# A change to a kernel

A Trainium2 kernel in raw Bass. Each change is traced through the code before it is run; then its result is given, and at the end why.

## The inputs

From the reference program:

~~~python
D_MODEL = 1024
BATCH = 1
SEQ = 256
DEPTH = 2
HEAD_DIM = 64
D_FF = 2816
MACARON_WEIGHT = 0.5
NORM_EPS = 1e-6
QBLK = 128
GATHER_QBLK = 16
NEG_INF = -1e30
FORCE_SCORE = 1e9
REL_BUCKETS = 32
REL_MAX_DIST = 1024
A_SLOT = 0
C_SLOT = 8
D_SLOT = 16
REL_SLOTS = 24
A_HEADS = 8
A_KV_HEADS = 2
A_WINDOW = 128
B_HEADS = 8
MLA_Q_RANK = 256
MLA_KV_RANK = 128
MLA_NOPE = 64
MLA_ROPE = 32
MLA_V = 64
ROPE_THETA = 10000.0
C_HEADS = 8
C_KV_HEADS = 2
CMP_BLOCK = 32
CMP_STRIDE = 16
CMP_HIDDEN = 256
SEL_BLOCK = 64
SEL_TOPK = 8
NSA_WINDOW = 256
D_HEADS = 8
MOBA_BLOCK = 256
MOBA_TOPK = 3
AB_COLS = (A_HEADS * HEAD_DIM, A_KV_HEADS * HEAD_DIM, A_KV_HEADS * HEAD_DIM, MLA_Q_RANK, MLA_KV_RANK, MLA_ROPE)
CD_COLS = (C_HEADS * HEAD_DIM,) + (C_KV_HEADS * HEAD_DIM,) * 6 + (3 * C_HEADS,) + (D_HEADS * HEAD_DIM,) * 3
AB_OUT = A_HEADS * HEAD_DIM + B_HEADS * MLA_V
CD_OUT = C_HEADS * HEAD_DIM + D_HEADS * HEAD_DIM
kernel_name = 'hybrid_swa_mla_nsa_moba_macaron'
def setup_inputs(seed: int = 0) -> dict:
    key = jax.random.key(seed)
    keys = iter(jax.random.split(key, 64))
    def normal(shape, scale):
        return scale * jax.random.normal(next(keys), shape, jnp.float32)
    def dense(fan_in, fan_out):
        return normal((fan_in, fan_out), fan_in ** -0.5)
    def gain(n):
        return 1.0 + normal((n,), 0.05)
    def add_ffn(d, prefix):
        d[prefix + '_pre'] = gain(D_MODEL)
        d[prefix + '_post'] = gain(D_MODEL)
        d[prefix + '_wg'] = dense(D_MODEL, D_FF)
        d[prefix + '_wu'] = dense(D_MODEL, D_FF)
        d[prefix + '_wd'] = dense(D_FF, D_MODEL)
    d = {}
    d['x'] = normal((BATCH, SEQ, D_MODEL), 1.0)
    d['rel_bias_table'] = normal((REL_BUCKETS, REL_SLOTS), 0.3)
    add_ffn(d, 'l0_ffn1')
    d['l0_mix_pre'] = gain(D_MODEL)
    d['l0_mix_post'] = gain(D_MODEL)
    d['l0_w_in'] = dense(D_MODEL, sum(AB_COLS))
    d['l0_sinks'] = normal((A_HEADS,), 0.5)
    d['l0_mla_q_norm'] = gain(MLA_Q_RANK)
    d['l0_mla_w_uq'] = dense(MLA_Q_RANK, B_HEADS * (MLA_NOPE + MLA_ROPE))
    d['l0_mla_kv_norm'] = gain(MLA_KV_RANK)
    d['l0_mla_w_ukv'] = dense(MLA_KV_RANK, B_HEADS * (MLA_NOPE + MLA_V))
    d['l0_w_out'] = dense(AB_OUT, D_MODEL)
    add_ffn(d, 'l0_ffn2')
    add_ffn(d, 'l1_ffn1')
    d['l1_mix_pre'] = gain(D_MODEL)
    d['l1_mix_post'] = gain(D_MODEL)
    d['l1_w_in'] = dense(D_MODEL, sum(CD_COLS))
    d['l1_nsa_pe_k'] = normal((CMP_BLOCK, HEAD_DIM), 0.3)
    d['l1_nsa_pe_v'] = normal((CMP_BLOCK, HEAD_DIM), 0.3)
    d['l1_nsa_wk1'] = dense(CMP_BLOCK * HEAD_DIM, CMP_HIDDEN)
    d['l1_nsa_wk2'] = dense(CMP_HIDDEN, HEAD_DIM)
    d['l1_nsa_wv1'] = dense(CMP_BLOCK * HEAD_DIM, CMP_HIDDEN)
    d['l1_nsa_wv2'] = dense(CMP_HIDDEN, HEAD_DIM)
    d['l1_w_out'] = dense(CD_OUT, D_MODEL)
    add_ffn(d, 'l1_ffn2')
    return d
def setup_inputs(seed=0):
    import zlib
    import numpy as np
    out = dict(_drawn_inputs(seed))
    spreads = {}
    factors = {'l0_sinks': 7.022,
     'l0_ffn2_post': 3.419,
     'l1_ffn1_post': 3.712,
     'l1_nsa_pe_k': 5.097,
     'l1_ffn2_pre': 2.966,
     'l1_ffn2_post': 4.397,
     'l1_mix_post': 3.24}
    for name, (base, spread) in spreads.items():
        noise = np.random.default_rng([zlib.crc32(name.encode()), seed]).standard_normal(out[name].shape)
        drawn = base * np.exp(spread * noise) if base else spread * noise
        out[name] = jnp.asarray(drawn.astype(out[name].dtype))
    for name, factor in factors.items():
        out[name] = (out[name] * factor).astype(out[name].dtype)
    return out
~~~

## The kernel

This version passes the check below. Parts that the changes do not touch are left out, as marked.

~~~python
import math
from contextlib import ExitStack
import numpy as np
import concourse.bass as bass
from concourse import mybir
F32 = mybir.dt.float32
F32R = mybir.dt.float32r
ALU = mybir.AluOpType
ACT = mybir.ActivationFunctionType
AX = mybir.AxisListType.X
P = 128
PART = P // 2
SEQ = 256
TILES = SEQ // P
D = 1024
# ... lines 16 to 20 left out
HEADS = 8
# ... lines 22 to 24 left out
CMP_BLOCK, CMP_STRIDE, CMP_HID = 32, 16, 256
NCMP = (SEQ - CMP_BLOCK) // CMP_STRIDE + 1
CPAD = 16
# ... lines 28 to 37 left out
FC = FB // P
PEEL = 3
MAIN = KD * 512
DOWN = FC * D
# ... lines 42 to 53 left out
def trunk(nc, a, out):
# ... lines 55 to 77 left out
    def first_start(n, i):
        return sum(FIRST_PIECES[n][:i])
    def first_count(n, i):
        if i in WITH_MAIN[n]:
            return True, 2 * n + WITH_MAIN[n].index(i) + 1
        return False, sum(len(sizes) - 2 for sizes in FIRST_PIECES[:n]) + sum(j not in WITH_MAIN[n] for j in range(i)) + 1
    job_counts = [("ka", 1), ("lat", 3), ("qa", 2), ("kvk", 1), ("ks", 1), ("kvv", 1), ("qc", 2),
                  ("kw", 1), ("qd", 2), ("kd", 2)]
    job_base, n = {}, 0
    for name, k in job_counts:
        job_base[name] = n
        n += k
    XT_GROUPS = ((0,), (1, 2), (3, 4), (5, 6, 7))
    TURNS = {name: i for i, name in enumerate(("norm1", "out0", "norm2", "norm3", "norm4", "out1", "norm5"))}
    proj_base = {"w_in0": 0, "w_in1": 2 * len(MIX0_BLOCKS)}
    rstd_base, n = {}, 0
    for name, k in [("pre0", 2), ("post0", 2), ("pre1", 2), ("lat", 4), ("post1", 2), ("pre2", 2), ("post2", 2),
                    ("pre3", 2), ("post3", 2), ("pre4", 2), ("post4", 2), ("pre5", 2), ("post5", 2)]:
        rstd_base[name] = n
        n += k
    n_rstd = n
    ss_of, n = {}, 0
    for name, r in rstd_base.items():
        for i in range(4 if name == "lat" else 2):
            ss_of[r + i] = n
            n += 2 if name.startswith("post") else 1
    n_ss = n
    OUT = {"w_in0": [4, 8, 10], "up": [12, 16], "w_in1": [20, 22, 28, 30, 32, 34]}
    ATT = {"swa": 0, "mla": 1, "slc": 2, "win": 3, "moba": 4}
    UNITS = TILES * HEADS
    LAST_BASE = 2 * UNITS
    LAST_STEPS = ([(("slc", 0, hh), ("win", 0, hh)) for hh in range(HEADS)] + [(("slc", 1, hh),) for hh in range(HEADS)] +
                  [((name, t, hh),) for hh in range(HEADS) for name, t in (("win", 1), ("moba", 0))] +
                  [(("moba", 1, hh),) for hh in range(HEADS)])
    ALL_STEPS = LAST_BASE + len(LAST_STEPS)
    OUT_AT = {("swa", 0): 1, ("swa", 1): 2, ("mla", 0): 3, ("mla", 1): 4, ("cmp", 0): 5, ("cmp", 1): 6, ("slc", 0): 7,
              ("win", 0): 8, ("slc", 1): 9, ("win", 1): 10, ("moba", 0): 11, ("moba", 1): 12}
    HEAD_BANK = {("swa", 0): 6, ("swa", 1): 7, ("mla", 0): 6, ("mla", 1): 7, ("cmp", 0): 6, ("cmp", 1): 7, ("slc", 0): 6,
                 ("win", 0): 7, ("slc", 1): 1, ("win", 1): 7, ("moba", 0): 6, ("moba", 1): 1}
    FREED_BY = {("mla", 0): ("swa", 0), ("mla", 1): ("swa", 1), ("slc", 0): ("cmp", 0), ("win", 0): ("cmp", 1),
                ("win", 1): ("win", 0), ("moba", 0): ("slc", 0), ("moba", 1): ("slc", 1)}
    LAG_T, LAG_V = 3, 5
    AHEAD = {"swa": 4, "slc": 5}
    with ExitStack() as ctx:
        def sb(name, shape, dt=F32):
            return ctx.enter_context(nc.sbuf_tensor(name, shape, dt))
        def sem(name):
            return ctx.enter_context(nc.semaphore(name))
        ps = ctx.enter_context(nc.psum_tensor("ps", [P, 8, 512], F32))
        with nc.sbuf_tensor("lead", [P, 2 * HEADS * SEQ + MAIN], F32) as lead:
            pass
        bias = sb("bias", [P, 2 * HEADS, SEQ])
        raw = sb("raw", [P, 2, MAIN])
        w_hi = sb("w_hi", [P, 2, MAIN], F32R)
        w_lo = sb("w_lo", [P, 2, MAIN], F32R)
        with nc.sbuf_tensor("mix_k", [P, 2 * DOWN], F32R) as mix_k:
            pass
        raw_down = sb("raw_down", [P, DOWN])
        down_hi = sb("down_hi", [P, DOWN], F32R)
        down_lo = sb("down_lo", [P, DOWN], F32R)
        x = sb("x", [P, TILES, D])
        with nc.sbuf_tensor("moba_k", [P, TILES, D], F32R) as moba_k:
            pass
        xn = sb("xn", [P, TILES, D])
        xt_hi = sb("xt_hi", [P, KD, SEQ], F32R)
        xt_lo = sb("xt_lo", [P, KD, SEQ], F32R)
        gpost = sb("gpost", [P, D])
        h = sb("h", [P, TILES, FB])
        ht_hi = sb("ht_hi", [P, FC, SEQ], F32R)
        ht_lo = sb("ht_lo", [P, FC, SEQ], F32R)
        with nc.sbuf_tensor("end_hi", [P, DOWN], F32R) as end_hi, nc.sbuf_tensor("end_lo", [P, DOWN], F32R) as end_lo, \
                nc.sbuf_tensor("end_ht", [P, 2, FC, SEQ], F32R) as end_ht:
            pass
        heads = sb("heads", [P, 2 * DOWN])
        logit = sb("logit", [P, 3, SEQ])
        probt = sb("probt", [P, 3, SEQ])
        ident = sb("ident", [P, P])
        causal = sb("causal", [P, SEQ])
        cmp_off = sb("cmp_off", [P, TILES, CPAD])
        cmp_ok = sb("cmp_ok", [P, TILES, CPAD])
        small = sb("small", [P, S_COLS])
        half = sb("half", [P, 1])
        spare = sb("spare", [P, 1])
        sumsq = sb("sumsq", [P, n_ss])
        meansq = sb("meansq", [P, n_rstd])
        rstd = sb("rstd", [P, n_rstd])
        low = sb("low", [P, len(ATT) * UNITS])
        total = sb("total", [P, len(ATT) * UNITS])
        share = sb("share", [P, len(ATT) * UNITS])
        cmp_low = sb("cmp_low", [P, TILES, HEADS])
        cmp_sum = sb("cmp_sum", [P, TILES, HEADS])
        neg_sinks = sb("neg_sinks", [P, HEADS])
        sink_exp = sb("sink_exp", [P, UNITS])
        gate = sb("gate", [P, TILES, 3 * HEADS])
        hid = sb("hid", [P, 2, 2 * NCMP])
        rows_dram = nc.dram_tensor("bias_rows", [SLOTS, ROW], F32, kind="Internal").ap()
        qk = heads[:, 0:10 * SEQ].rearrange("p (s c) -> p s c", s=10)
        val = heads[:, 10 * SEQ:14 * SEQ].rearrange("p (t c) -> p t c", t=TILES)
        val2 = heads[:, 14 * SEQ:16 * SEQ].rearrange("p (t a c) -> p t a c", t=TILES, a=2)
        raw_end = xn[:, :, :].rearrange("p t c -> p (t c)")
        end_ht_hi, end_ht_lo = end_ht[:, 0, :, :], end_ht[:, 1, :, :]
        gcol = small[:, 0:G_COLS]
        w2v = small[:, S_W2V:S_W2K].rearrange("p (k d) -> p k d", k=2)
        w2k = small[:, S_W2K:S_ROPE].rearrange("p (k a d) -> p k a d", k=2, a=2)
        rope_cs = small[:, S_ROPE:S_SINKS].rearrange("p (t c) -> p t c", t=TILES)
        sinks = small[:, S_SINKS:S_COLS]
        zeros = nc.const_aps.tensor(0.0, (P, P), F32)
        first = lead[:, 2 * HEADS * SEQ + MAIN - KD - KD * (SEQ + 512):]
        first_gain = first[:, 0:KD]
        first_chunks = first[:, KD:].rearrange("p (k c) -> p k c", k=KD)
        first_xt = first_chunks[:, :, 0:SEQ]
        stage = xn
        bias_rows = logit[0:SLOTS, :, :].rearrange("p t c -> p (t c)")[:, 0:ROW]
        attn = raw_down[:, :].rearrange("p (t c) -> p t c", t=TILES)
        latent = val2[:, :, :, :].rearrange("p t a c -> p t (a c)")[:, :, 0:MLA_KV + ROPE]
        stack_q = end_hi[:, :].rearrange("p (s c) -> p s c", s=HEADS)
        stack_k = end_lo[:, 0:4 * SEQ].rearrange("p (low g c) -> p low g c", low=2, g=2)
        mla_qt = bias[:, HEADS:2 * HEADS, :]
        mla_kt = qk
        lat_hi = down_hi[:, 0:3 * SEQ].rearrange("p (k t) -> p k t", k=3)
        lat_lo = down_lo[:, 0:3 * SEQ].rearrange("p (k t) -> p k t", k=3)
        hid_rows = gpost[:, 0:512].rearrange("p (a b j c) -> p a b j c", a=2, b=2, j=4)
        mix_q = end_hi[:, :].rearrange("p (s c) -> p s c", s=HEADS)
        sel_keys = mix_k[:, 0:DOWN].rearrange("p (low c) -> p low c", low=2)[:, :, 512:1024]\
            .rearrange("p low (g c) -> p low g c", g=2)
        win_keys = mix_k[:, DOWN:DOWN + 4 * SEQ].rearrange("p (low g c) -> p low g c", low=2, g=2)
        def both_keys(low_part, g, width):
            sel, win = sel_keys[:, low_part, g, 0:width], win_keys[:, low_part, g, 0:width]
            return bass.AP(tensor=sel.tensor, offset=sel.offset,
                           ap=[list(sel.ap[0]), [win.offset - sel.offset, 2], list(sel.ap[1])])
        moba_q = down_lo[:, :].rearrange("p (s c) -> p s c", s=HEADS)
        def moba_slots(i, par):
            lows = (down_hi[:, 1024 + 512 * par:1536 + 512 * par].rearrange("p (k c) -> p k c", k=2) if i == 0 else
                    (ht_hi, ht_lo)[par][:, :, :])
            return (moba_q[:, 4 * par + 2 * i:4 * par + 2 * i + 2, :],
                    moba_k[:, par, 512 * i:512 * i + 512].rearrange("p (k c) -> p k c", k=2), lows)
        def moba_keys(hh):
            _, hi, lo = moba_slots(hh // 4, hh % 2)
            return hi[:, hh % 4 // 2, :], lo[:, hh % 4 // 2, :]
        kcmp = end_ht[:, 0, 0, 0:4 * CPAD].rearrange("p (g low c) -> p g low c", g=2, low=2)
        kcmp_zero = end_ht[:, 0, 0, 0:4 * CPAD].bitcast(F32)
        hid_cols = probt[:, 0:2, :].rearrange("p a b -> p (a b)").rearrange("p (a b j c) -> p a b j c", a=2, b=2, j=4)
        mla_q = xn[:, :, 0:HEADS * MLA_K].rearrange("p t (h c) -> p t h c", h=HEADS)
        zk = logit[:, :, :].rearrange("p a b -> p (a b)")[:, 0:480].rearrange("p (m g c) -> p m g c", m=16, g=2)
        zv = heads[:, 8 * SEQ:8 * SEQ + 480].rearrange("p (m g c) -> p m g c", m=16, g=2)
        vcmp = h[:, :, :].rearrange("p g (a d) -> p g a d", a=4)
        branches = [flat.rearrange("p (h d) -> p h d", h=HEADS)
                    for flat in (h[:, :, :].rearrange("p t c -> p (t c)"), heads[:, 8 * SEQ:10 * SEQ])]
        hid_weights = bias[:, :, :].rearrange("p s c -> p (s c)").rearrange("p (m c) -> p m c", c=CMP_HID)
        def bias_of_slot(slot, keys):
            first = bias[:, slot, keys - 1:keys]
            return bass.AP(tensor=first.tensor, offset=first.offset, ap=[list(first.ap[0]), [-1, keys]])
        def latent_unit(u):
            return ATT["mla"] * UNITS <= u < (ATT["mla"] + 1) * UNITS
        def parts_of(u):
            if u < LAST_BASE:
                return ((("swa", "mla")[u // UNITS], u % UNITS // HEADS, u % HEADS),)
            return LAST_STEPS[u - LAST_BASE]
        def width_of(u):
            return sum(P * (t + 1) for _, t, _ in parts_of(u))
        def cols_of(u):
            at = 0
            for name, t, hh in parts_of(u):
                yield name, t, hh, slice(at, at + P * (t + 1)), column(name, t, hh)
                at += P * (t + 1)
        def column(name, t, hh):
            return UNITS * ATT[name] + HEADS * t + hh
        def units_by(u):
            return sum(len(parts_of(v)) for v in range(u + 1))
        def last_step(name, t):
            return max(u for u in range(ALL_STEPS) if (name, t, HEADS - 1) in parts_of(u))
        def own_bank(u):
            if u < UNITS * ATT["mla"]:
                return u % 6
            if latent_unit(u):
                return (1, 3, 4, 5, 2, 0)[(u - UNITS * ATT["mla"]) % 6]
            return (4, 5, 2, 0, 3)[(u - LAST_BASE) % 5]
        def score_bank(u):
            return ps[:, own_bank(u), SEQ:2 * SEQ]
# ... lines 257 to 263 stand in the diff
        def copied(u):
            mine = copied_by_act(u)
            return (pt_by_act if mine else pt_copied), sum(copied_by_act(v) == mine for v in range(u + 1))
# ... lines 267 to 273 stand in the diff
        first_hi, first_lo = sem("first_hi"), sem("first_lo")
        gate_landed, gate_hi = sem("gate_landed"), sem("gate_hi")
        small_landed, rows_landed = sem("small_landed"), sem("rows_landed")
        main_landed = [sem("main_landed0"), sem("main_landed1")]
        late_landed = [sem("late_landed0"), sem("late_landed1")]
        down_landed, end_landed = sem("down_landed"), sem("end_landed")
        gpost_landed = sem("gpost_landed")
        rows_stored, first_bias_landed, bias_landed = sem("rows_stored"), sem("first_bias_landed"), sem("bias_landed")
        main_hi, main_lo = sem("main_hi"), sem("main_lo")
        d_hi, d_lo = sem("d_hi"), sem("d_lo")
        end_ready, end_h, end_l = sem("end_ready"), sem("end_h"), sem("end_l")
        const_step, table_loaded = sem("const_step"), sem("table_loaded")
        ss_ready, ms_ready, rstd_ready = sem("ss_ready"), sem("ms_ready"), sem("rstd_ready")
        y_ready = sem("y_ready")
        y_scaled, x_new = sem("y_scaled"), sem("x_new")
        xt_ready, xt_h, xt_done = sem("xt_ready"), sem("xt_h"), sem("xt_done")
        t_ready, t_hi, t_done = sem("t_ready"), sem("t_hi"), sem("t_done")
        gu_ready, silu_done, h_ready = sem("gu_ready"), sem("silu_done"), sem("h_ready")
        ht_ready, ht_h, ht_l = sem("ht_ready"), sem("ht_h"), sem("ht_l")
        down_used = sem("down_used")
        rows_step = sem("rows_step")
        proj_ready, proj_out = sem("proj_ready"), sem("proj_out")
        up_ready, up_q_out, kv_out = sem("up_ready"), sem("up_q_out"), sem("kv_out")
        mla_turned, mla_q_done, mla_q_by_act = sem("mla_turned"), sem("mla_q_done"), sem("mla_q_by_act")
        lat_scaled, rope_turned, rope_out, rope_spread = sem("lat_scaled"), sem("rope_turned"), sem("rope_out"), sem("rope_spread")
        rope_step = sem("rope_step")
        scores_ready, logits_ready, probs_ready = sem("scores_ready"), sem("logits_ready"), sem("probs_ready")
        pt_ready, pt_copied, pt_by_act = sem("pt_ready"), sem("pt_copied"), sem("pt_by_act")
        pv_ready, head_out, share_step = sem("pv_ready"), sem("head_out"), sem("share_step")
        branch_added = sem("branch_added")
        sink_added, sink_done = sem("sink_added"), sem("sink_done")
        hid_landed = sem("hid_landed")
        hid_ready, hid_done, hid_turned = sem("hid_ready"), sem("hid_done"), sem("hid_turned")
        hid_summed, hid_low = sem("hid_summed"), sem("hid_low")
        hid_spread, hid_zero = sem("hid_spread"), sem("hid_zero")
        cmp_kv_ready, cmp_kv_done, vcmp_zero = sem("cmp_kv_ready"), sem("cmp_kv_done"), sem("vcmp_zero")
        cmp_s_ready, cmp_step, cmp_e, cmp_p_ready = sem("cmp_s_ready"), sem("cmp_step"), sem("cmp_e"), sem("cmp_p_ready")
        stack_hi, keys_doubled = sem("stack_hi"), sem("keys_doubled")
        mix_hi, mix_doubled, kcmp_hi = sem("mix_hi"), sem("mix_doubled"), sem("kcmp_hi")
        moba_hi, moba_doubled, moba_zeroed = sem("moba_hi"), sem("moba_doubled"), sem("moba_zeroed")
        neg_sinks_ready = sem("neg_sinks_ready")
        cmp_t_ready, cmp_t_done, cmp_o_ready = sem("cmp_t_ready"), sem("cmp_t_done"), sem("cmp_o_ready")
        gate_exp, gate_done = sem("gate_exp"), sem("gate_done")
        stored = sem("stored")
        block = ctx.enter_context(nc.Block())
        scale_a = -HEAD ** -0.5
        N_CONST = 9
        ROPE_K, ROPE_Q = 6, 18
        def main_view(buf, n, k, width):
            return buf[:, n % 2, k * 512:k * 512 + width]
        def wait_block_used(eng, n, g=lambda c, k: c):
            if n < 0:
                return
            s = next(s for s in reversed(STAGES) if first_block[s] <= n)
            m = n - first_block[s]
            if s in FFNS:
                eng.wait_ge(gu_ready, g(2 * (FFNS.index(s) * FBLOCKS + m + 1), 2))
            elif s == "l0_mix":
                if m < len(MIX0_BLOCKS):
                    eng.wait_ge(proj_ready, 2 * (m + 1))
                elif m == len(MIX0_BLOCKS):
                    eng.wait_ge(up_ready, 8)
# ... lines 336 to 427 left out
        def _(sp):
# ... lines 429 to 443 left out
            def load_constants():
                sp.dma_start(bias_rows, a["bias_rows"]).then_inc(rows_landed, 16)
                sp.dma_start(small[:, :], a["small"]).then_inc(small_landed, 16)
                sp.dma_start(gpost[:, :], bass.AP(tensor=a[f"{STAGES[0]}_post"].tensor, offset=0, ap=[[0, P], [1, D]]))\
# ... lines 448 to 543 left out
        def _(pool):
# ... lines 545 to 550 left out
            step(pool.affine_select(out=ident[:, :], in_=ident[:, :], compare_op=ALU.not_equal, fill=1.0,
                                    base=0, pattern=[[-1, P]], channel_multiplier=1))
# ... lines 553 to 556 left out
            step(pool.affine_select(out=causal[:, P:SEQ], in_=causal[:, P:SEQ], compare_op=ALU.is_ge, fill=BIG,
                                    base=0, pattern=[[-1, P]], channel_multiplier=1))
            for m, fill in ((cmp_off, BIG), (cmp_ok, 0.0)):
                step(pool.affine_select(out=m[:, :, :], in_=m[:, :, :], compare_op=ALU.is_ge, fill=fill,
                                        base=1 - CMP_BLOCK, pattern=[[P, TILES], [-CMP_STRIDE, CPAD]],
# ... lines 562 to 623 left out
            for r in range(n_rstd):
# ... lines 625 to 645 left out
                if r == rstd_base["post4"]:
                    pool.wait_ge(rstd_ready, r)
                    pool.wait_ge(x_new, 4 * 4)
                    pool.memset(gpost[:, 0:512], 0.0).then_inc(hid_zero, 1)
# ... lines 650 to 672 left out
                if r == last_r:
                    pass
# ... lines 675 to 685 left out
        def _(act):
# ... lines 687 to 696 left out
            def load_gpost(s):
                act.dma_start(gpost[:, :], bass.AP(tensor=a[f"{s}_post"].tensor, offset=0, ap=[[0, P], [1, D]]))\
# ... lines 699 to 720 left out
            def turned_hi(name, t, gain=None, groups=range(len(XT_GROUPS))):
                base = TURNS[name]
                for i in groups:
                    group = XT_GROUPS[i]
                    act.wait_ge(xt_ready, 8 * base + 4 * t + i + 1)
# ... lines 726 to 797 left out
                        act.wait_ge(down_used, g(u * (FBLOCKS - 1) + jc, 1))
                    act.activation(ht_hi[:, :, :], ps[:, 6, :].rearrange("p (c t) -> p c t", c=FC), ACT.Copy)\
                       .then_inc(ht_h, 1)
                def turned_end(t):
                    act.wait_ge(*((end_ready, u + 1), (ht_ready, d0 + FBLOCKS))[t])
                    if u == 0:
                        act.wait_ge(rows_stored, 16)
                    src = ps[:, 6, :].rearrange("p (c t) -> p c t", c=FC)[:, :, t * P:(t + 1) * P]
                    act.activation(end_ht_hi[:, :, t * P:(t + 1) * P], src, ACT.Copy).then_inc((end_h, ht_h)[t], 1)
                def down_rows(jc, part, g):
                    if isinstance(jc, int) and jc == FBLOCKS - 1:
                        act.wait_ge(end_landed, 16 * (u + 1))
                        act.activation(down_part(end_hi, part), down_part(raw_end, part), ACT.Copy).then_inc(d_hi, 1)
                        return
                    if part == 0:
                        act.wait_ge(down_landed, g(16 * (u * (FBLOCKS - 1) + jc + 1), 16))
                    act.activation(down_part(down_hi, part), down_part(raw_down, part), ACT.Copy).then_inc(d_hi, 1)
                def behind(jc, g):
                    turned_h(jc, g)
                    for part in range(2):
                        down_rows(jc, part, g)
                def step(jc, g, which=(0, 1)):
                    if jc >= 1:
                        behind(jc - 1, g)
                    silu(jc, 0, g)
                    if both_first(u, jc):
                        silu(jc, 1, g)
                    split_main(n0 + jc + 1, g, which)
                    if not both_first(u, jc):
                        silu(jc, 1, g)
                def fixed(c, k):
                    return c
                def first_step():
                    silu(0, 0, fixed)
                    silu(0, 1, fixed)
                    split_first(1, 4)
                    split_first(1, 5)
                if u == 0:
                    first_step()
                else:
                    step(0, fixed, which=(1,))
                step(1, fixed)
                with act.Fori(0, (FBLOCKS - PEEL) // 2) as i:
                    for q in range(2):
                        step(2 + q, lambda c, k, i=i: c + (2 * k if k != 32 else 32) * i)
                behind(FBLOCKS - 2, fixed)
                silu(FBLOCKS - 1, 0, fixed)
                for part in range(2):
                    down_rows(FBLOCKS - 1, part, fixed)
                turned_end(0)
                if n0 + FBLOCKS < total_blocks:
                    split_main(n0 + FBLOCKS)
                silu(FBLOCKS - 1, 1, fixed)
                join(s_no, lambda: turned_end(1))
            def project_out(j0, s_no, copies, tiles=range(TILES)):
                for t in tiles:
                    r = rstd_base[f"pre{s_no}"] + t
                    act.wait_ge(rstd_ready, r + 1)
                    act.wait_ge(proj_ready, j0 + t + 1)
                    for dst, src in copies(t):
                        act.activation(dst, src, ACT.Copy, scale=rstd[:, r:r + 1]).then_inc(proj_out, 1)
            def copy(u):
# ... lines 860 to 866 stand in the diff
                    act.wait_ge(logits_ready, units_by(u - 1) + i + 1)
                    act.activation(prob_slot(u)[:, keys], prob_slot(u)[:, keys], ACT.Exp,
                                   bias=low[:, at:at + 1], scale=-1.0, accum_out=total[:, at:at + 1]).then_inc(probs_ready, 1)
            def exps_ahead(name, ns=None):
                for n in ns or range(AHEAD[name]):
                    exp(UNITS * ATT[name] + n)
            def exps(name, count=UNITS, aside={}, copies=0):
                base = UNITS * ATT[name]
                ahead = AHEAD.get(name, 0)
                for u in range(base + copies, base + ahead - 2):
                    if copied_by_act(u):
                        copy(u)
                for u in range(base + ahead, base + count):
                    n = u % UNITS
                    t = n // HEADS
                    exp(u)
                    if u - base in aside:
                        aside[u - base]()
                    if u - base >= 2 and copied_by_act(u - 2):
                        copy(u - 2)
                    if u < UNITS and n % HEADS == HEADS - 1:
                        act.wait_ge(sink_added, t + 1)
                        cols = slice(HEADS * t, HEADS * (t + 1))
                        act.activation(sink_exp[:, cols], sink_exp[:, cols], ACT.Exp).then_inc(sink_done, 1)
            first_norm()
            ffn(0, 0)
            n0 = first_block["l0_mix"]
            j0 = proj_base["w_in0"]
            split_main(n0 + 1, which=(1,))
            project_out(j0, 1, lambda t: [(stage[:, t, 0:256], ps[:, 4 + t, 0:256]),
                                          (latent[:, t, :], ps[:, 4 + t, 256:416])])
            act.wait_ge(proj_out, OUT["w_in0"][0])
            lat, lat_r = ss_of[rstd_base["lat"]], rstd_base["lat"]
            for r, (src, width) in enumerate([(stage[:, 0, 0:256], MLA_Q), (stage[:, 1, 0:256], MLA_Q),
                                              (latent[:, 0, 0:MLA_KV], MLA_KV), (latent[:, 1, 0:MLA_KV], MLA_KV)]):
                act.activation(h[:, r % 2, 0:width], src, ACT.Square, accum_out=sumsq[:, lat + r:lat + r + 1])\
                   .then_inc(ss_ready, 1)
                if r == 1:
                    act.wait_ge(ss_ready, lat + 2)
            split_main(n0 + 2)
            project_out(j0 + 2, 1, lambda t: [(stage[:, t, 640:768], ps[:, 2 + t, 0:P]),
                                              (stage[:, t, 768:1024], ps[:, 2 + t, P:3 * P])])
            split_main(n0 + 3)
            for t in range(TILES):
                act.wait_ge(rstd_ready, lat_r + 3 + t)
                kv_latent = latent[:, t, 0:MLA_KV]
                act.activation(kv_latent, kv_latent, ACT.Copy, scale=rstd[:, lat_r + 2 + t:lat_r + 3 + t]).then_inc(lat_scaled, 1)
            act.wait_ge(t_ready, job_base["ka"] + 1)
            for g in range(2):
                rows = slice(64 * g, 64 * g + 64)
                act.activation(stack_k[rows, 0, g, :], t_bank(job_base["ka"])[rows, :], ACT.Copy).then_inc(stack_hi, 1)
            for k in range(3):
                job = job_base["lat"] + k
                act.wait_ge(t_ready, job + 1)
                act.activation(lat_hi[:, k, :], t_bank(job), ACT.Copy, scale=gcol[:, G_Q + k:G_Q + k + 1])\
                   .then_inc(t_hi, 1)
            def queries_hi(t):
                act.wait_ge(t_ready, job_base["qa"] + t + 1)
                for par in range(2):
                    src, hi, _ = stacked_q(t, par)
                    act.activation(hi, src, ACT.Copy, scale=scale_a).then_inc(stack_hi, 1)
# ... lines 928 to 954 left out
            exps("mla", aside={8: lambda: latent_values(1)})
            turned_hi("out0", 0)
            act.wait_ge(pv_ready, 2 * UNITS)
# ... lines 958 to 1027 left out
            copy(LAST_BASE)
            project_out(j0 + 10, 4, lambda t: [(val[:, t, :], ps[:, 2 - t, :])], tiles=(1,))
            exps("slc", ALL_STEPS - LAST_BASE, copies=1)
            turned_hi("out1", 0)
            act.wait_ge(pv_ready, ALL_STEPS)
# ... lines 1033 to 1037 left out
        def _(pe):
# ... lines 1039 to 1214 left out
            def attention(parts, base, count, turned=None, aside={}):
                def scores(u):
                    names = [name for name, _, _ in parts_of(u)]
                    name, t, hh = parts_of(u)[0]
                    if latent_unit(u) and (u - base) % 2 == 0 and u - base < HEADS:
                        pe.wait_ge(*((mla_q_done, 1), (mla_q_done, 2), (mla_q_by_act, 1), (mla_q_done, 3))[(u - base) // 2])
                        if u == base:
                            pe.wait_ge(kv_out, 2)
                            pe.wait_ge(rope_spread, 1)
                    if u == UNITS * ATT["mla"] + 3:
                        pe.wait_ge(proj_out, OUT["up"][0] + 2)
                    if u == UNITS * ATT["mla"] + 4:
                        pe.wait_ge(proj_out, OUT["up"][0] + 3)
                    _, q_of, k_of, _ = parts[name]
                    depth = 6 if u < LAST_BASE else 5
                    if u - base >= depth:
# ... lines 1231 to 1237 left out
                    if u == LAST_BASE + 2:
                        pe.wait_ge(proj_out, OUT["w_in1"][5] - 1)
                    if u == LAST_BASE + 3:
                        pe.wait_ge(cmp_t_done, 1)
                    if u == LAST_BASE + 4:
                        pe.wait_ge(t_done, job_base["qd"] + 1)
                    if u == LAST_BASE:
# ... lines 1245 to 1264 left out
                def values(u):
                    pe.wait_ge(*copied(u))
                    for name, t, hh, cols, _ in cols_of(u):
                        if hh == 0 and (name, t) in FREED_BY:
                            pe.wait_ge(head_out, OUT_AT[FREED_BY[name, t]])
                        if (name, t, hh) == ("mla", 0, 0):
                            pe.wait_ge(mla_q_done, 3)
                        if (name, t, hh) == ("mla", 1, 0):
# ... lines 1273 to 1283 left out
                    ins.then_inc(pv_ready, 1)
                ahead = AHEAD.get(parts_of(base)[0][0], 0)
                def first_scores(ns=range(ahead)):
                    for n in ns:
                        scores(base + n)
                def first_turns():
                    for n in range(LAG_T, ahead):
                        turn_probs(base + n - LAG_T)
                def run():
                    if by_pairs(base):
# ... lines 1294 to 1298 left out
                def pair(n):
                    turned_ahead = max(ahead - LAG_T, 0)
                    for v in (n - 1, n):
                        if ahead <= v < count:
                            scores(base + v)
                    for v in (n - 4, n - 3):
                        if turned_ahead <= v < count:
                            turn_probs(base + v)
                    if turned and n == count + LAG_V:
                        turn_first_rows()
                    for v in (n - 7, n - 6):
                        if 0 <= v < count:
                            values(base + v)
# ... lines 1312 to 1314 left out
                def turn_first_rows():
                    pe.wait_ge(logits_ready, units_by(base + count - 1))
                    for v in range(base + count - (6 if base < LAST_BASE else 5), base + count - 3):
                        pe.wait_ge(*copied(v))
                    pe.wait_ge(head_out, OUT_AT[parts_of(base + count - 1)[0][0], 0])
# ... lines 1320 to 1322 left out
                def step(n):
                    if n < count:
                        scores(base + n)
                    if n in aside:
                        aside[n]()
                    if LAG_T <= n < count + LAG_T:
                        turn_probs(base + n - LAG_T)
                    if turned and n == count + LAG_T - 1:
                        turn_first_rows()
                    if n >= LAG_V and (n - LAG_V) % 2 == 1:
                        values(base + n - LAG_V - 1)
                        values(base + n - LAG_V)
# ... lines 1335 to 1368 left out
            first_swa, turn_first_swa, run_swa = attention({"swa": ("swa", lambda hh: stack_q[:, hh, :], lambda hh: (stack_k[:, 0, hh // 4, :], stack_k[:, 1, hh // 4, :]),
                                                    lambda kt, hh: stage[:, kt, 896 + HEAD * (hh // 4):896 + HEAD * (hh // 4) + HEAD])},
                                           0, UNITS, aside={UNITS + 1: lambda: turn_rope_keys()})
# ... lines 1372 to 1397 left out
            for u in range(UNITS - 3, UNITS):
                pe.wait_ge(*copied(u))
            pe.wait_ge(logits_ready, UNITS)
# ... lines 1401 to 1433 left out
            _, _, run_mla = attention({"mla": ("mla", lambda hh: mla_qt[0:MLA_K, hh, :], lambda hh: (mla_kt[0:MLA_K, hh, :],),
                                            lambda kt, hh: val[:, kt, hh * HEAD:(hh + 1) * HEAD])}, UNITS, UNITS,
                                   turned="out0", aside=mla_aside)
            run_mla()
            w_out("out0", n0 + 4, 1, OUT_AT["mla", 1])
# ... lines 1439 to 1510 left out
            def compressed_values(t):
                pe.wait_ge(t_done, job_base["kd"] + t + 1)
                pe.wait_ge(cmp_t_done, 1)
                for g in range(2):
                    ins = mm(ps[:, 6 + t, g * 256:(g + 1) * 256], probt[:, t, g * P:(g + 1) * P],
                             vcmp[:, g, :, :].rearrange("p a d -> p (a d)"), True, True)
                ins.then_inc(cmp_o_ready, 1)
            first_last, turn_first_probs, run_last = attention({
# ... lines 1519 to 1524 left out
                LAST_BASE, ALL_STEPS - LAST_BASE, turned="out1")
# ... lines 1526 to 1534 left out
        def _(dve):
# ... lines 1536 to 1569 left out
            def y_scale(s_no, t, parts=range(2)):
# ... lines 1571 to 1574 left out
                for part in parts:
                    cols = slice(part * 512, part * 512 + 512)
                    dve.wait_ge(ss_ready, ss_of[r + t] + part + 1)
                    dve.scalar_tensor_tensor(xn[:, t, cols], ps[:, 2 * t + part, :], weight, gpost[:, cols],
# ... lines 1579 to 1639 left out
                    dve.wait_ge(d_hi, g(2 * (d0 + jc) + part + 1, 2))
                    at_end = isinstance(jc, int) and jc == FBLOCKS - 1
                    rows, hi, lo = (raw_end, end_hi, end_lo) if at_end else (raw_down, down_hi, down_lo)
                    dve.tensor_tensor(down_part(lo, part), down_part(rows, part), down_part(hi, part).bitcast(F32),
                                      ALU.subtract).then_inc(d_lo, 1)
                def behind(jc, g):
                    turned_h(jc, g)
                    for part in range(2):
                        down_rows(jc, part, g)
                def step(jc, g, which=(0, 1)):
                    if jc >= 1:
                        behind(jc - 1, g)
                    mul(jc, 0, g)
                    if both_first(u, jc):
                        mul(jc, 1, g)
                    split_main(n0 + jc + 1, g(2 * (n0 + jc + 1) + 1, 2), which)
                    if not both_first(u, jc):
                        mul(jc, 1, g)
                    turn_h(jc, g)
                def fixed(c, k):
                    return c
                def first_step():
                    mul(0, 0, fixed)
                    mul(0, 1, fixed)
                    split_first(1, 4)
                    split_first(1, 5)
                if u == 0:
                    first_step()
                else:
                    step(0, fixed, which=(1,))
                step(1, fixed)
                with dve.Fori(0, (FBLOCKS - PEEL) // 2) as i:
                    for q in range(2):
                        step(2 + q, lambda c, k, i=i: c + 2 * k * i)
                behind(FBLOCKS - 2, fixed)
                mul(FBLOCKS - 1, 0, fixed)
                for part in range(2):
                    down_rows(FBLOCKS - 1, part, fixed)
                turned_end(0)
                if n0 + FBLOCKS < total_blocks:
                    split_main(n0 + FBLOCKS)
                mul(FBLOCKS - 1, 1, fixed)
                join(s_no, lambda: turned_end(1))
            def link(ins):
                shares[0] += 1
                ins.then_inc(share_step, 1)
                dve.wait_ge(share_step, shares[0])
            def attention(parts, base, count, sums, outputs, turned=None, aside={}):
                def logits(u):
                    dve.wait_ge(scores_ready, u + 1)
                    if u >= 6:
                        dve.wait_ge(pt_ready, u - 5)
                    for name, _, hh, keys, at in cols_of(u):
                        first = neg_sinks[:, hh:hh + 1] if name == "swa" else 3.0e38
                        dve.tensor_tensor_reduce(prob_slot(u)[:, keys], score_bank(u)[:, keys],
                                                 parts[name](hh, keys.stop - keys.start), 1.0, first, ALU.add, ALU.min,
                                                 low[:, at:at + 1]).then_inc(logits_ready, 1)
                    if u < UNITS and u % HEADS == HEADS - 1:
                        dve.wait_ge(logits_ready, u + 1)
                        cols = slice(u + 1 - HEADS, u + 1)
                        dve.tensor_tensor(sink_exp[:, cols], low[:, cols], sinks[:, :], ALU.add).then_inc(sink_added, 1)
                def copy(u):
# ... lines 1702 to 1708 stand in the diff
                    for n in ns:
                        logits(base + n)
                def first_copies():
                    for n in range(LAG_T, ahead):
                        if not copied_by_act(base + n - LAG_T):
                            copy(base + n - LAG_T)
                def run():
                    for n in range(ahead, count + LAG_V + 1):
                        step(n)
                def turned_copy(n):
                    if LAG_T <= n < count + LAG_T and not copied_by_act(base + n - LAG_T):
                        copy(base + n - LAG_T)
                def step(n):
                    if n < count:
                        logits(base + n)
                    if n in aside:
                        aside[n]()
                    turned_copy(n)
                    if n - LAG_T + 1 in sums:
                        sums[n - LAG_T + 1]()
                    if turned and n == count + LAG_T:
                        turned_lo(turned, 0)
                    if n - LAG_V in outputs:
                        outputs[n - LAG_V]()
                return first_logits, first_copies, run
            def head_bank(name, t):
                return ps[:, HEAD_BANK[name, t], :].rearrange("p (h d) -> p h d", h=HEADS)
            def columns(name, t):
                return slice(column(name, t, 0), column(name, t, HEADS))
            def shares_of(name, t, extra=False, gate_no=None):
                cols = columns(name, t)
                dve.wait_ge(probs_ready, units_by(last_step(name, t)))
                source = total[:, cols]
                if extra:
                    dve.wait_ge(sink_done, t + 1)
                    link(dve.tensor_tensor(share[:, cols], source, sink_exp[:, HEADS * t:HEADS * (t + 1)], ALU.add))
                    source = share[:, cols]
                link(dve.reciprocal(share[:, cols], source))
                if gate_no is not None:
                    link(dve.tensor_tensor(share[:, cols], share[:, cols],
                                           gate[:, t, HEADS * gate_no:HEADS * (gate_no + 1)], ALU.mult))
            def shares_of_both(t):
                dve.wait_ge(probs_ready, units_by(last_step("win", t)))
                both = slice(column("slc", 0, 0), column("moba", 0, 0))
                shares_at, totals_at = (buf[:, both].rearrange("p (b t h) -> p t b h", b=2, t=TILES)[:, t, :, :]
                                        for buf in (share, total))
                link(dve.reciprocal(shares_at, totals_at))
                link(dve.tensor_tensor(shares_at, shares_at, gate[:, t, HEADS:3 * HEADS].rearrange("p (b h) -> p b h", b=2),
                                       ALU.mult))
            def shares_of_next():
                dve.wait_ge(probs_ready, units_by(last_step("moba", 0)))
                both, gated = slice(column("win", 1, 0), column("moba", 0, HEADS)), columns("win", 1)
                link(dve.reciprocal(share[:, both], total[:, both]))
                link(dve.tensor_tensor(share[:, gated], share[:, gated], gate[:, 1, 2 * HEADS:3 * HEADS], ALU.mult))
            def scale(name, t, col):
                dve.wait_ge(pv_ready, last_step(name, t) + 1)
                dst = attn[:, t, col:col + 512].rearrange("p (h d) -> p h d", h=HEADS)
                dve.tensor_tensor(dst, head_bank(name, t), spread(share[:, columns(name, t)], [P, HEADS, HEAD]),
                                  ALU.mult).then_inc(head_out, 1)
            def scale_branch(i, name, t):
                dve.wait_ge(pv_ready, last_step(name, t) + 1)
                if i >= 2:
# ... lines 1771 to 1824 left out
            first_swa, _, run_swa = attention({"swa": lambda hh, keys: bias_of_slot(hh, keys)}, 0, UNITS,
                                           {8: lambda: shares_of("swa", 0, extra=True), 16: lambda: shares_of("swa", 1, extra=True)},
                                           {8: lambda: scale("swa", 0, 0), 16: lambda: scale("swa", 1, 0)},
                                           aside={UNITS + 3: lambda: rope_keys()})
# ... lines 1829 to 1844 left out
            _, _, run_mla = attention({"mla": lambda hh, keys: causal[:, SEQ - keys:SEQ]}, UNITS, UNITS,
                                   {8: lambda: shares_of("mla", 0), 16: lambda: shares_of("mla", 1)},
                                   {8: lambda: scale("mla", 0, 512), 16: lambda: scale("mla", 1, 512)},
# ... lines 1848 to 1967 left out
            dve.tensor_copy(probt[:, 0:2, :], ps[:, 0, :].rearrange("p (t c) -> p t c", t=TILES)).then_inc(cmp_t_done, 1)
# ... lines 1969 to 1974 left out
            first_last, copy_first_probs, run_last = attention(
                {"slc": lambda hh, keys: bias_of_slot(hh, keys), "win": lambda hh, keys: bias_of_slot(hh, keys),
                 "moba": lambda hh, keys: bias_of_slot(HEADS + hh, keys)}, LAST_BASE, ALL_STEPS - LAST_BASE,
# ... lines 1978 to 2041 left out
~~~

## The check

Each version is built for the chip and then run in the instruction-level simulator with its race detector on. The run must end, and the outputs must be finite and agree with the reference within bounds. A version can fail by a data race, a semaphore race, a deadlock, NaN or inf, wrong values, a read of memory that it has not written, or a refusal by the build. The simulator fills memory that was never written with NaN and refuses most reads of bytes that still belong to an earlier tile.

## Change 1, to the kernel above

~~~diff
--- before.py
+++ after.py
@@ -257,7 +257,7 @@
         def turned_bank(u):
             return ps[:, own_bank(u), 0:SEQ]
         def by_pairs(base):
-            return base != UNITS * ATT["mla"]
+            return base == LAST_BASE
         def copied_by_act(u):
             by_turns = LAST_BASE + 2 * HEADS <= u < LAST_BASE + 4 * HEADS
             return u // UNITS != ATT["mla"] and u % HEADS in ((0, 3, 6) if by_turns else (0, 2))
@@ -267,7 +267,12 @@
         def prob_slot(u):
             return logit[:, u % 6, :] if u % 6 < 3 else gpost[:, (u % 6 - 3) * SEQ:(u % 6 - 2) * SEQ]
         def probt_slot(u):
-            return probt[:, u % 4, :] if u % 4 < 3 else gpost[:, 3 * SEQ:4 * SEQ]
+            if u >= LAST_BASE and u % 6 >= 4:
+                return heads[:, (u % 6 - 4) * SEQ:(u % 6 - 3) * SEQ]
+            slot = u % 6 if u >= LAST_BASE else u % 4
+            return probt[:, slot, :] if slot < 3 else gpost[:, 3 * SEQ:4 * SEQ]
+        def slot_read(u):
+            return u - 3 if u < LAST_BASE else max(u - 5, LAST_BASE)
         x_landed = [sem(f"x_landed{t}") for t in range(TILES)]
         first_x_hi, first_x_lo, first_x_dve = sem("first_x_hi"), sem("first_x_lo"), sem("first_x_dve")
         first_landed = [[sem(f"first_landed{n}_{i}") for i in range(len(m))] for n, m in enumerate(FIRST_PIECES)]
@@ -860,7 +865,7 @@
                 keys = width_of(u)
                 act.wait_ge(pt_ready, u + 1)
                 if u >= 4:
-                    act.wait_ge(pv_ready, u - 3)
+                    act.wait_ge(pv_ready, slot_read(u))
                 act.activation(probt_slot(u)[:, 0:keys], turned_bank(u)[:, 0:keys], ACT.Copy).then_inc(pt_by_act, 1)
             def exp(u):
                 for i, (_, _, _, keys, at) in enumerate(cols_of(u)):
@@ -1702,7 +1707,7 @@
                     keys = width_of(u)
                     dve.wait_ge(pt_ready, u + 1)
                     if u >= 4:
-                        dve.wait_ge(pv_ready, u - 3)
+                        dve.wait_ge(pv_ready, slot_read(u))
                     dve.tensor_copy(probt_slot(u)[:, 0:keys], turned_bank(u)[:, 0:keys]).then_inc(pt_copied, 1)
                 ahead = AHEAD.get(parts_of(base)[0][0], 0)
                 def first_logits(ns=range(ahead)):
~~~

### Trace

1. The hunks, in order.
   - `by_pairs` becomes true only for `base == LAST_BASE`. The "swa" pass (base 0) leaves the paired PE loop.
   - `probt_slot` gives `u >= LAST_BASE` six slots: `probt` 0 to 2, `gpost[:, 768:1024]`, `heads[:, 0:256]` and `heads[:, 256:512]`. `slot_read` is new.
   - The ACT `copy` waits for `pv_ready` at `slot_read(u)`.
   - The DVE `copy` does the same.

2. Constants. UNITS = 16 and LAST_BASE = 32. LAST_STEPS has 8 + 8 + 16 + 8 = 40 entries, so ALL_STEPS = 72. `heads` is `2 * DOWN` = 4096 floats wide, which is 16 × 256, and `val2` ends at `16 * SEQ`. The new slots are in bounds. The widest step is "slc" 0 plus "win" 0, or one t = 1 part, or a single t = 0 part: at most 256 columns. The width fits.

3. PE loop for swa. The loop bounds inside PE `run` are left out; `step` itself is printed.
   - `ahead` is 4, so `first_turns` gives `turn_probs(0)`.
   - n = 4: scores 4, turn 1. n = 5: scores 5, turn 2; (5-5)%2 = 0, so no values.
   - n = 6: scores 6, turn 3, values 0 and 1.
   - n = 12: scores 12, turn 9, values 6 and 7.
   - n = 18: turn 15, values 12 and 13. n = 20: values 14 and 15.

   The DVE loop runs to `count + LAG_V`, 21, so it covers the same n. If PE does likewise, each unit is scored, turned and summed once.

4. Can swa deadlock in this order? At n, values(n-5) needs copied(n-5). Its turn was issued at n-2.
   - Its copy waits for `pv_ready` u-3 = n-8, that is values(n-9). With n even, values(n-8) and values(n-7) were issued at n-2, so this is met.
   - For copy 4: `pv_ready` 1 comes at n = 6, and turn 4 is at n = 7.
   - Scores from n = 6 have depth 6 and would need copied(n-6); the wait line is left out. That unit was turned three steps earlier.
   - DVE logits(n) waits `pt_ready` n-5, turned at n-3.
   - ACT does exp(u) and then copy(u-2). Copy 0 comes before exp 4, copy 2 after it, copies 8 and 10 after exp 10 and 12. Unit 14 has 14%8 = 6, so it belongs to DVE.

   No cycle appears.

5. Sums and outputs of swa. `scale("swa", 0, 0)` runs at DVE n = 13 and waits for `pv_ready` 8, given at PE n = 12. PE reaches that with scores(12) and turn(9), both fed by DVE steps up to 12. `scale("swa", 1, 0)` runs at n = 21 and waits for 16, given at n = 20. Both waits are met.

6. The aside `turn_rope_keys` at `UNITS + 1` = 17. `if n in aside` calls it in `step`, before turn 14. Values 10 and 11 were issued at n = 16, so PE has already waited for copied(11). In a pair at 17, `values` covers n-7 and n-6, also 10 and 11, so PE has waited for no more copies there. The body and bank of the aside are left out. DVE's `rope_keys` is at 19, later than what PE needs to reach 17. The printed lines show no fault; the hidden body stays a small risk.

7. Slots of the last pass. 32%6 = 2 gives `probt` 2; 33 gives `gpost` 768 on; 34 gives `heads` 0:256; 35 gives `heads` 256:512; 36 gives `probt` 0; 37 gives `probt` 1; 38 gives `probt` 2 again. A slot returns after 6. Copy 38 waits for max(33, 32) = 33, and `ins.then_inc(pv_ready, 1)` comes once per `values`, so 33 means values(32) completed. Copy 71 waits for 66, meaning values(65), the unit of the same slot. The reuse distance is exact. Matmuls complete in program order by the Trainium skill's TensorE page, so the count on the last one covers both parts.

8. First use of each slot. For 32 to 37 the wait is 32: all mla values are finished. This closes the change from modulus 4 to modulus 6 (mla unit 30 used slot 2, 31 used `gpost`). For 32 the old wait was 29, so the new one is stricter. Does it block? mla's PE values precede `turn_first_probs`, and copy 32 needs `pt_ready` 33 anyway. No block.

9. Compressed probabilities. DVE writes `probt[:, 0:2, :]` and `compressed_values` reads it. Formerly unit 32 wrote `probt` 0; now the first writers of 0 and 1 are 36 and 37, further back. `hid_cols` also stays in 0:2. Slot 2, taken by 32, has no other printed alias.

10. `gpost[:, 768:1024]` at unit 33. `prob_slot` ends at 768 and `hid_rows` at 512. The pool memset covers 0:512. Its last user is now unit 69, not 71, so a later reload has no later reader to wait for. This is disjoint and ordered.

11. `heads[:, 0:512]` at 34 (ACT) and 35 (DVE). Printed aliases: `qk` slots 0 and 1, and `mla_kt`, which is `qk`. The mla score reads precede `pv_ready` 32 on PE, closed by the new max. `zv` and `branches[1]` begin at `8 * SEQ`, `val` at 10, `val2` at 14. Does layer 1 use `qk` slots 0 and 1? The printed query and key sources for the last pass are `mix_q` in `end_hi`, `mix_k`, `moba_q` in `down_lo`, and `moba_k` with its low halves in `down_hi`, `ht_hi` and `ht_lo`; none is in `heads`. The qc, ks, kw and qd splitting lines are left out, so a deferred use cannot be excluded.

12. Looser waits. With `pv_ready` u-5 in place of u-3, does any neighbour lose an order? `scale` waits for its own `pv_ready`; `values` waits for `head_out` before a reused head bank, and bank 1 is outside (4, 5, 2, 0, 3). The turned half depends on `pt_ready` and copied counts, which are unchanged. In pair n, values(n-7) was enough for the old wait on copy n-3, so the looser one cannot hang. PE alone raises `pv_ready`, so no competing increment appears.

13. Legality. `heads` is an F32 SBUF tensor like `probt`; ACT and DVE may copy PSUM to SBUF, and PE reads SBUF. No allocation is added.

14. Weighing. Nothing printed fails. The riskiest access is copy 34 into `heads[:, 0:256]`. The `max(u - 5, LAST_BASE)` wait closes it against mla, while its layer 1 users are partly unseen. If it failed, a race over `qk` or over the bank of the moved aside would be the likeliest form. The forecast is a pass.

Verdict before the run: it passes the check (chance of passing: 82 in 100).

### Result

The version read memory that it had not written, or went out of bounds.

~~~text
RuntimeError: Attempt to read data for sbuf tensor end_hi (id: 24) accessed memory that's potentially conflicting with
  - heads (line 123, 
~~~

## Trying a fix

The message refuses a read through `end_hi` (id 24) because its bytes conflict with `heads` (line 123); the rest is cut. `end_hi` is allocated and released just before `heads`, so its `DOWN` columns are `heads[:, 0:2048]`. `mix_q` is `end_hi` as eight 256-column slots, and the last pass takes its "slc" and "win" queries there. The `heads` branch added to `probt_slot` writes units 34 and 35 over query slots 0 and 1, which later head units still read. Step 11 overlooked this overlay. Both added slots have the slip. A repair needs 256 columns for each outside every live overlay. `causal` is read by the MLA logits, and `w2v` with `w2k` likely only by the compression, so both areas are finished first. `xn` holds `moba_k`; `raw_down` and `down_hi` hold `mix_k`.

~~~diff
--- before.py
+++ after.py
@@ -269,5 +269,5 @@
         def probt_slot(u):
             if u >= LAST_BASE and u % 6 >= 4:
-                return heads[:, (u % 6 - 4) * SEQ:(u % 6 - 3) * SEQ]
+                return causal[:, :] if u % 6 == 5 else small[:, S_W2V:S_W2V + SEQ]
             slot = u % 6 if u >= LAST_BASE else u % 4
             return probt[:, slot, :] if slot < 3 else gpost[:, 3 * SEQ:4 * SEQ]
~~~

Queries in `mix_q` stay intact. With 64-wide heads, `w2v` and `w2k` hold 128 + 256 = 384 columns, so the 256-column slot ends before the rope table; `causal` has exactly 256. Copies 34 and 35 wait for turns that PE issues in `run_last`, likely after every compression matmul. The six-slot waits are unchanged. A left-out layer 1 read of `causal` or of the weights, or a fault in the swa order, is the remaining risk, and a moderate one. Chance of passing: 80 in 100.

The patched version passed the check.

The run confirms that the overlap with the queries is cured and that all six slots stay, with no added wait; the patched version was not run on a chip. The patch gives up the contents of `causal` and of 256 columns of `small` after the first such copies. That no later left-out line reads them, and that `w2k` is 64 wide, was a guess, which the pass supports. The two new slots were not tested apart. The lines that name the queries of the last pass, and the start of its first turns, are left out as well. That later head units read slots 0 and 1 of `mix_q` is inferred from the printed views and from the refused read of `end_hi`.

## Why change 1 failed

The rule comes from the allocation pattern: a tensor opened in a `with` that only does `pass` gives its bytes back, and the `sb(...)` calls that follow reuse them, while its views stay in use. Before the change, the last pass copied probabilities only into `probt` and `gpost[:, 768:1024]`, away from `mix_q`. A chip would be harmed (not run): the bytes are physically the same, so probabilities replace queries and scores come out wrong.

The trace in hindsight. Step 11 went wrong. It listed `mix_q` in `end_hi` and concluded "none is in `heads`", comparing Python names instead of addresses. Step 2 had already derived that `heads` is 4096 floats, so DOWN = 2048, which with the printed allocations was enough to see the overlap.

Step 11's list of aliases held only views sliced from `heads`, such as `qk` and `val`. Step 14 then said "Nothing printed fails", which was false, and named `qk` as the unseen danger. Copy 34 was rightly picked as the riskiest access, but its closing wait, `max(u - 5, LAST_BASE)`, orders it only against the mla pass. It cannot protect queries that the last pass itself goes on reading.

The slot arithmetic of step 7 holds, and so does the loop order of steps 3 and 4, which the patched version keeps.

To carry over. When a change writes a new slice of an existing buffer in raw code like this, lay out the allocations by address, including every tensor opened and closed in a `with ... pass` whose bytes reach the slice; such a tensor can span several later buffers. Then check every view on those bytes. A read of the older contents must be ordered before the new write, and no write through another view may fall between the new write and its last read.
